# A change to a kernel

A Trainium2 kernel in Tile. Each change is traced through the code before it is run; then its result is given, and at the end why.

## The inputs

From the reference program:

~~~python
D_MODEL = 1024
BATCH = 1
SEQ = 1024
DEPTH = 1
DEC_BATCH = 8
DEC_SEQ = 8
PAST_LEN = 8192
PAGE_SIZE = 128
EPS = 1e-6
POOL_WINDOWS = (2, 4, 8, 16)
N_POOL_GROUPS = len(POOL_WINDOWS)
D_POOL = D_MODEL // 2
POOL_GROUP = D_POOL // N_POOL_GROUPS
POOL_BUF = max(POOL_WINDOWS) - 1
SSM_EXPAND = 2
D_INNER = SSM_EXPAND * D_MODEL
HEAD_DIM = 64
N_HEADS = D_INNER // HEAD_DIM
N_BC_GROUPS = 4
HEADS_PER_GROUP = N_HEADS // N_BC_GROUPS
D_STATE = 128
CONV_W = 4
D_XBC = D_INNER + 2 * N_BC_GROUPS * D_STATE
CHUNK = 128
N_BRANCH = 2
SPLITS = (D_POOL, 2 * D_POOL, 2 * D_POOL + D_INNER, 2 * D_POOL + D_INNER + D_XBC,
          2 * D_POOL + D_INNER + D_XBC + N_HEADS)
IN_COLS = 2 * D_POOL + D_INNER + D_XBC + N_HEADS + N_BRANCH * D_MODEL
kernel_name = "pool_ssd_gated_hybrid_step"
_drawn_inputs = setup_inputs
def setup_inputs(seed: int = 0) -> dict:
    key = jax.random.key(seed)
    ks = jax.random.split(key, 24)
    nrm = lambda k, shape, s: jax.random.normal(k, shape, jnp.float32) * s
    dt0 = jnp.exp(jax.random.uniform(ks[13], (DEPTH, N_HEADS), jnp.float32, np.log(1e-3), np.log(1e-1)))
    return {
        "x_prompt": nrm(ks[0], (BATCH, SEQ, D_MODEL), 1.0),
        "x_sample": nrm(ks[1], (DEC_BATCH, DEC_SEQ, D_MODEL), 1.0),
        "state_pool": nrm(ks[2], (DEPTH, DEC_BATCH, POOL_BUF, D_POOL), 1.0),
        "state_conv": nrm(ks[3], (DEPTH, DEC_BATCH, CONV_W - 1, D_XBC), 1.0),
        "state_ssm": nrm(ks[4], (DEPTH, DEC_BATCH, N_HEADS, HEAD_DIM, D_STATE), 0.5),
        "c_prompt": nrm(ks[5], (BATCH, D_MODEL), 1.0),
        "c_sample": nrm(ks[6], (DEC_BATCH, D_MODEL), 1.0),
        "w_ada": nrm(ks[7], (DEPTH, D_MODEL, 3 * D_MODEL), 0.5 * D_MODEL ** -0.5),
        "b_ada": nrm(ks[8], (DEPTH, 3 * D_MODEL), 0.02),
        "norm_g": 1.0 + nrm(ks[9], (DEPTH, D_MODEL), 0.05),
        "w_in": nrm(ks[10], (DEPTH, D_MODEL, IN_COLS), D_MODEL ** -0.5),
        "conv_w": nrm(ks[11], (DEPTH, CONV_W, D_XBC), CONV_W ** -0.5),
        "conv_b": nrm(ks[12], (DEPTH, D_XBC), 0.02),
        "dt_bias": dt0 + jnp.log(-jnp.expm1(-dt0)),
        "a_log": jnp.log(jax.random.uniform(ks[14], (DEPTH, N_HEADS), jnp.float32, 1.0, 16.0)),
        "d_skip": 1.0 + nrm(ks[15], (DEPTH, N_HEADS), 0.1),
        "ssm_norm_g": 1.0 + nrm(ks[16], (DEPTH, D_INNER), 0.05),
        "pool_w": nrm(ks[17], (DEPTH, N_POOL_GROUPS, POOL_GROUP, POOL_GROUP), POOL_GROUP ** -0.5),
        "pool_scale": 1.0 + nrm(ks[18], (DEPTH, D_POOL), 0.1),
        "w_pool_out": nrm(ks[19], (DEPTH, D_POOL, D_MODEL), D_POOL ** -0.5),
        "w_ssm_out": nrm(ks[20], (DEPTH, D_INNER, D_MODEL), D_INNER ** -0.5),
        "w_o": nrm(ks[21], (DEPTH, D_MODEL, D_MODEL), D_MODEL ** -0.5),
        "final_g": 1.0 + nrm(ks[22], (D_MODEL,), 0.05),
    }
def setup_inputs(seed=0):
    import zlib
    import numpy as np
    out = dict(_drawn_inputs(seed))
    spreads = {}
    factors = {'d_skip': 8.0, 'ssm_norm_g': 7.011, 'pool_scale': 5.987}
    for name, (base, spread) in spreads.items():
        noise = np.random.default_rng([zlib.crc32(name.encode()), seed]).standard_normal(out[name].shape)
        drawn = base * np.exp(spread * noise) if base else spread * noise
        out[name] = __import__('jax').numpy.asarray(drawn.astype(out[name].dtype))
    for name, factor in factors.items():
        out[name] = (out[name] * factor).astype(out[name].dtype)
    return out
~~~

## The kernel

This version passes the check below. Parts that the changes do not touch are left out, as marked.

~~~python
from contextlib import ExitStack
import concourse.bass as bass
import concourse.tile as tile
from concourse import mybir
from concourse.masks import make_identity
from concourse._compat import with_exitstack
F32 = mybir.dt.float32
F32R = mybir.dt.float32r
AF = mybir.ActivationFunctionType
ALU = mybir.AluOpType
PSUM = bass.MemoryType.PSUM
# ... lines 12 to 17 stand in the diff
KT = D // P
SEQ = 1024
NB = 8
NS = 64
T = SEQ + NS
DI = 2048
NH = 32
NG = 4
DP = 512
DX = 3072
CH = 128
NC = SEQ // CH
EPS = 1e-6
C_UP, C_ZP, C_Z, C_X, C_DT, C_G = 0, 512, 1024, 3072, 6144, 6176
BLK = ((0, 384), (384, 384), (768, 320))
# ... lines 33 to 40 left out
):
    nc = tc.nc
    uid = [0]
    def nm(s):
        uid[0] += 1
        return f"{s}_{uid[0]}"
    cp = ctx.enter_context(tc.tile_pool(name="cp", bufs=1))
    hp = ctx.enter_context(tc.tile_pool(name="hp", bufs=16))
    gp = ctx.enter_context(tc.tile_pool(name="gp", bufs=13))
    wp = ctx.enter_context(tc.tile_pool(name="wp", bufs=3))
    sm = ctx.enter_context(tc.tile_pool(name="sm", bufs=2))
    dr = ctx.enter_context(tc.tile_pool(name="dr", bufs=1, space=DRAM))
    psA = ctx.enter_context(tc.tile_pool(name="psA", bufs=3, space=PSUM))
    psB = ctx.enter_context(tc.tile_pool(name="psB", bufs=5, space=PSUM))
    sp_cm = tc.tile_pool(name="sp", bufs=2)
    sp = sp_cm.__enter__()
    def G(shape, dt=F32):
        return gp.tile(shape, dt, tag="G", name=nm("G"))
    def H(shape, dt=F32R):
        return hp.tile(shape, dt, tag="H", name=nm("H"))
    def R(shape=(P, T), dt=F32):
        return sp.tile(list(shape), dt, tag="rp", name=nm("rp"), bufs=3)
    def PB():
        return psB.tile([P, 512], F32, tag="ps", name=nm("ps"))
    def PA():
        return psA.tile([P, 512], F32, tag="mm", name=nm("mm"))
    def const(shape, name, dt=F32):
        return cp.tile(shape, dt, tag=name, name=name)
    load = nc.sync.dma_start
    store_ = nc.scalar.dma_start
    mm = nc.tensor.matmul
    act = nc.scalar.activation
    V = nc.vector
    ident = const([P, P], "ident")
# ... lines 75 to 90 left out
    eps = const([P, 1], "eps")
# ... lines 92 to 98 left out
    va = sp.tile([120, P], F32, tag="va", name="va", bufs=2)
    vb = sp.tile([44, P], F32, tag="va", name="vb", bufs=2)
# ... lines 101 to 103 left out
    store_(vb[40:44, :], pool_scale[0].rearrange("(m p) -> m p", p=P))
    act(c9, c9, AF.Silu)
    scT = const([P, KT, NB + 1], "scT")
    scs = const([P, KT, 2, NB + 1], "scs", F32R)
    ps = PB()
    for k in range(KT):
        nc.tensor.transpose(ps[:, k * 9:k * 9 + 9], c9[:, k * P:(k + 1) * P], ident[:9, :9])
    V.tensor_copy(scT, ps[:, :72].rearrange("p (k b) -> p k b", b=9))
    V.tensor_copy(scs[:, :, 0, :], scT)
    V.tensor_tensor(scs[:, :, 1, :], scT, scs[:, :, 0, :].bitcast(F32), ALU.subtract)
    vT = const([P, 44], "vT")
    ps = PB()
    nc.tensor.transpose(ps[:, :44], vb, ident[:44, :44])
# ... lines 117 to 148 stand in the diff
        pv = ps[:, :144].rearrange("p (j a b) -> p j a b", a=2, b=9)
        mh_ = md[:, 8 * half:8 * half + 8, :]
        V.tensor_tensor(mh_, pv[:, :, 0, :], vT[:, 8 * half:8 * half + 8].unsqueeze(2).to_broadcast([P, 8, 9]), ALU.add)
# ... lines 152 to 199 stand in the diff
            ps = PA()
            for k in range(nk):
                hi, lo = w[k // 4]
                a, b = hi[:, k % 4, :ncols], lo[:, k % 4, :ncols]
                mm(ps[:ncols, :n], a, rh[k][:, o:o + n], start=(k == 0), stop=False)
                mm(ps[:ncols, :n], a, rl[k][:, o:o + n], start=False, stop=False)
                mm(ps[:ncols, :n], b, rh[k][:, o:o + n], start=False, stop=(k == nk - 1))
            with tc.high_priority(PRI):
# ... lines 208 to 215 stand in the diff
        load(dtb[:, 0:1], dt_bias[0].rearrange("(h o) -> h o", o=1))
        for hh in range(2):
            load(Dv[64 * hh:64 * hh + 64, :], d_skip[0].rearrange("(m h) -> h m", h=2)[hh].partition_broadcast(64),
                 allow_slow_non_contiguous=True)
# ... lines 220 to 225 stand in the diff
    acs_d = dr.tile([NH, T], F32, tag="acs_d", name="acs_d")
    E_d = dr.tile([NH, T], F32, tag="E_d", name="E_d")
    dtT = sp.tile([P, 9, NH], F32, tag="dtT", name="dtT", bufs=1)
    acT = sp.tile([P, 9, NH], F32, tag="acT", name="acT", bufs=1)
    wdT = sp.tile([P, 9, NH], F32, tag="wdT", name="wdT", bufs=1)
    wd3 = sp.tile([96, 2, NH], F32, tag="wd3", name="wd3", bufs=1)
    blk3 = sp.tile([96, 4], F32, tag="blk3", name="blk3", bufs=1)
# ... lines 233 to 240 stand in the diff
        F = 9 * NH
        ps = PB()
        V.memset(ps[NS:, 8 * NH:F], 0.0)
        for c in range(9):
            n = P if c < 8 else NS
            nc.tensor.transpose(ps[:n, c * NH:(c + 1) * NH], s[:, c * P:c * P + n], ident[:NH, :NH])
        def tmp(tag, bufs):
            return sp.tile([P, 512], F32, tag=tag, name=nm(tag), bufs=bufs)[:, :F]
        x = tmp("xd", 2)
        V.tensor_copy(x, ps[:, :F])
        r, e, q, s2, p = tmp("xd", 2), tmp("xw", 1), tmp("h0", 2), tmp("h0", 2), tmp("hT", 1)
        V.tensor_scalar(r, x, 0.0, None, ALU.max)
        act(e, x, AF.Abs)
# ... lines 254 to 267 left out
            act(A, A, AF.Exp)
        a = q
        V.scalar_tensor_tensor(a.rearrange("p (c h) -> p c h", h=NH), dtT, -1.0,
                               A.unsqueeze(1).to_broadcast([P, 9, NH]), ALU.mult, ALU.mult)
        pa = PB()
        mm(pa[:, :256], mask, a[:, :256], start=True, stop=True)
        mm(pa[:NS, 256:F], maskS.rearrange("p b i -> p (b i)"), a[:NS, 256:F], start=True, stop=True)
        pt = PB()
        mm(pt[:, :256], ones, a[:, :256], start=True, stop=True)
        mm(pt[:NS, 256:F], blkS, a[:NS, 256:F], start=True, stop=True)
        ac = acT.rearrange("p c h -> p (c h)")
        wd = wdT.rearrange("p c h -> p (c h)")
        for n, f in ((P, slice(0, 256)), (NS, slice(256, F))):
# ... lines 281 to 291 stand in the diff
            cs = range(c0, min(c0 + 4, 9))
            n = sum(P if c < 8 else NS for c in cs)
            ps = PB()
            for c in cs:
                m = P if c < 8 else NS
# ... lines 297 to 303 stand in the diff
    def pool_loads():
        load(pwt, pool_w[0].rearrange("g c d -> c g d"))
        load(new_pool_s[0, :, 0:7, :], state_pool[0, :, 8:15, :])
    ph_, pl_, yp_ = [None] * 4, [None] * 4, [None] * 4
# ... lines 308 to 314 stand in the diff
            def done(o, n, ps):
                e = min(o + n, SEQ) - o
                act(up[:, 15 + o:15 + o + e], ps[:, :e], AF.Copy)
                if e < n:
                    act(us[:, :, 15:23], ps[:, e:n].rearrange("p (b t) -> p b t", t=8), AF.Copy)
            yield done
            V.memset(up[:, 0:15], 0.0)
            ps = PB()
            nc.tensor.transpose(ps[:, :120], stp, ident[:120, :120])
            V.tensor_copy(us[:, :, 0:15], ps[:, :120].rearrange("p (b t) -> p b t", t=15))
            u64 = sp.tile([P, NB, 8], F32, tag="hT", name=nm("u64"), bufs=1)
            nc.gpsimd.tensor_copy(u64, us[:, :, 15:23])
            ps = PB()
            nc.tensor.transpose(ps[:15, :P], up[:, SEQ:SEQ + 15], ident)
            nc.tensor.transpose(ps[:NS, P:2 * P], u64.rearrange("p b t -> p (b t)"), ident)
            o15 = sp.tile([NS, 2, P], F32, tag="xw", name=nm("o15"), bufs=1)
# ... lines 331 to 340 left out
                bv = sp.tile([P, NB, 23], F32, tag="hst", name=nm("bv"))
# ... lines 342 to 345 left out
            d = G([P, T])
            V.scalar_tensor_tensor(d[:, :SEQ], a[:, 15:], 1.0 / wn, up[:, 15:], ALU.mult, ALU.subtract)
            e = sm.tile([P, 15], F32, tag="edge", name=nm("edge"), bufs=1)
            V.tensor_tensor(e[:, :wn - 1], a[:, 15:15 + wn - 1], rc[:, :wn - 1], ALU.mult)
            V.tensor_tensor(d[:, :wn - 1], e[:, :wn - 1], up[:, 15:15 + wn - 1], ALU.subtract)
            V.scalar_tensor_tensor(d[:, SEQ:].rearrange("p (b t) -> p b t", t=8), av[:, :, 15:], 1.0 / wn,
                                   us[:, :, 15:], ALU.mult, ALU.subtract)
            y = G([P, T])
            for o, n in BLK:
                ps = PB()
                mm(ps[:, :n], pwt[:, gi, :], d[:, o:o + n], start=True, stop=True)
                act(y[:, o:o + n], ps[:, :n], AF.Copy, scale=pscl[:, gi:gi + 1])
            yp_[gi] = y
# ... lines 359 to 365 stand in the diff
            y = yp_[gi]
            V.tensor_tensor(y, y, sz, ALU.mult)
            hi, lo = G([P, T], F32R), G([P, T], F32R)
            act(hi, y, AF.Copy)
            V.tensor_tensor(lo, y, hi.bitcast(F32), ALU.subtract)
            ph_[gi], pl_[gi] = hi, lo
        return run
    def projected(f):
        def run(w):
            it = f(w)
            done = next(it)
            proj(w, done)
            for _ in it:
# ... lines 379 to 391 stand in the diff
            pass
        for x in its:
            pass
    gs_d = [dr.tile([P, T], F32, tag=f"gs{m}", name=f"gs{m}") for m in range(8)]
    m1_d = [dr.tile([P, T], F32, tag=f"m1{m}", name=f"m1{m}") for m in range(8)]
    P_d = [dr.tile([P, T], F32, tag=f"P{m}", name=f"P{m}") for m in range(8)]
    def P_unit(m):
        def run(w):
            pt = G([P, T])
            def done(o, n, ps):
                act(pt[:, o:o + n], ps[:, :n], AF.Copy)
            gemm(w, ph_, pl_, 4, done)
            store_(P_d[m], pt)
        return run
    def gpool_unit(m):
        def run(w):
            pt = R()
            load(pt, P_d[m])
            sg = G([P, T])
            def done(o, n, ps):
                act(sg[:, o:o + n], ps[:, :n], AF.Sigmoid)
                nc.gpsimd.tensor_tensor(pt[:, o:o + n], pt[:, o:o + n], sg[:, o:o + n], ALU.mult)
            proj(w, done)
            store_(m1_d[m], pt)
        return run
    def gssm_unit(m):
        def run(w):
            sg = G([P, T])
            def done(o, n, ps):
                act(sg[:, o:o + n], ps[:, :n], AF.Sigmoid)
            proj(w, done)
# ... lines 423 to 440 stand in the diff
            rp = R([P, 3 + SEQ])
            rsm = sm.tile([P, NB, 11], F32, tag="rsm", name=nm("rsm"), bufs=2)
            V.memset(rp[:, 0:3], 0.0)
            stc = sm.tile([24, P], F32, tag="stc", name=nm("stc"), bufs=2)
            load(stc, state_conv[0, :, :, mc * P:(mc + 1) * P].rearrange("b t c -> (b t) c"))
            ps = PB()
            nc.tensor.transpose(ps[:, :24], stc, ident[:24, :24])
            act(rsm[:, :, 0:3], ps[:, :24].rearrange("p (b t) -> p b t", t=3), AF.Copy)
            def done(o, n, ps):
                e = min(o + n, SEQ) - o
                act(rp[:, 3 + o:3 + o + e], ps[:, :e], AF.Copy)
                if e < n:
                    act(rsm[:, :, 3:11], ps[:, e:n].rearrange("p (b t) -> p b t", t=8), AF.Copy)
            proj(w, done)
            t27 = sm.tile([P, 27], F32, tag="t27", name=nm("t27"), bufs=2)
            nc.gpsimd.tensor_copy(t27[:, 0:3], rp[:, SEQ:SEQ + 3])
            nc.gpsimd.tensor_copy(t27[:, 3:27].rearrange("p (b t) -> p b t", t=3), rsm[:, :, 8:11])
            ps = PB()
            nc.tensor.transpose(ps[:27, :P], t27, ident)
            o27 = sm.tile([27, P], F32, tag="o27", name=nm("o27"), bufs=2)
            act(o27, ps[:27, :P], AF.Copy)
            store_(new_conv_p[0, 0, :, mc * P:(mc + 1) * P], o27[0:3])
            store_(new_conv_s[0, :, :, mc * P:(mc + 1) * P], o27[3:27])
            d = G([P, T])
            dv = d[:, SEQ:].rearrange("p (b t) -> p b t", t=8)
            V.tensor_scalar(d[:, :SEQ], rp[:, 0:SEQ], cvT[:, mc:mc + 1], cvT[:, 96 + mc:97 + mc], ALU.mult, ALU.add)
            V.tensor_scalar(dv, rsm[:, :, 0:8], cvT[:, mc:mc + 1], cvT[:, 96 + mc:97 + mc], ALU.mult, ALU.add)
            for k in range(1, 4):
                cw = cvT[:, 24 * k + mc:24 * k + mc + 1]
                V.scalar_tensor_tensor(d[:, :SEQ], rp[:, k:k + SEQ], cw, d[:, :SEQ], ALU.mult, ALU.add)
                V.scalar_tensor_tensor(dv, rsm[:, :, k:k + 8], cw, dv, ALU.mult, ALU.add)
            act(d, d, AF.Silu)
            store(d)
        return run
    xt_ = [None] * 16
# ... lines 476 to 480 left out
    hst = [None] * NG
    def ssd_chunk(g, c):
        S = P if c < NC else NS
        o = c * P
        Bf, Cf = Bt_[g], Ct_[g]
        dec = sp.tile([P, 8, P], F32, tag="dec", name=nm("dec"))
        load(dec[:S, :, :S], acs_d[8 * g:8 * g + 8, o:o + S].partition_broadcast(S))
        if c > 0:
            E2 = sp.tile([P, 4, P], F32, tag="E2", name=nm("E2"))
            for hh in range(2):
                load(E2[64 * hh:64 * hh + 64, :, :S],
                     E_d[8 * g:8 * g + 8, o:o + S].rearrange("(q h) t -> h q t", h=2)[hh].partition_broadcast(64))
        px = PB()
        for q in range(4):
            nc.tensor.transpose(px[:S, q * P:(q + 1) * P], xt_[4 * g + q][:, o:o + S], ident)
        pxv = px[:S].rearrange("p (h d) -> p h d", d=64)
        xd = sp.tile([P, 8, 64], F32, tag="xd", name=nm("xd"))
        V.tensor_tensor(xd[:S], pxv, dtT[:S, c, 8 * g:8 * g + 8].unsqueeze(2).to_broadcast([S, 8, 64]), ALU.mult)
        if c < NC:
            xw = sp.tile([P, 8, 64], F32, tag="xw", name=nm("xw"), bufs=1)
            nc.gpsimd.tensor_tensor(xw, xd, wdT[:, c, 8 * g:8 * g + 8].unsqueeze(2).to_broadcast([P, 8, 64]), ALU.mult)
# ... lines 502 to 509 stand in the diff
        V.tensor_tensor(cb[:S, :S], pc[:S, :S],
                        mask[:S, :S] if c < NC else maskS.rearrange("p b i -> p (b i)"), ALU.mult)
        for h in range(8):
            V.tensor_scalar(dec[:S, h, :S], dec[:S, h, :S], acT[:S, c, 8 * g + h:8 * g + h + 1], 0.0,
                            ALU.subtract, ALU.min)
        act(dec[:S, :, :S], dec[:S, :, :S], AF.Exp)
        V.tensor_tensor(dec[:S, :, :S], dec[:S, :, :S], cb[:S, :S].unsqueeze(1).to_broadcast([S, 8, S]), ALU.mult)
        pi = PB()
        for h in range(8):
            q, hh = divmod(h, 2)
            mm(pi[64 * hh:64 * hh + 64, q * S:(q + 1) * S], xd[:S, h, :], dec[:S, h, :S], start=True, stop=True)
        if c == NC:
            pn = PB()
            rep = R([P, 5, 2, 3, 32])
            for q in range(5):
                src = xt_[4 * g + q] if q < 4 else Bf
                nc.gpsimd.tensor_copy(rep[:, q], src[:, o:o + S].rearrange("p (a i) -> p a i", i=32)
                                      .unsqueeze(2).to_broadcast([P, 2, 3, 32]))
            for hf in range(2):
                px = PB()
                for q in range(4):
                    nc.tensor.transpose(px[:96, q * P:(q + 1) * P], rep[:, q, hf].rearrange("p a i -> p (a i)"), ident)
                pb = PB()
                nc.tensor.transpose(pb[:96, :P], rep[:, 4, hf].rearrange("p a i -> p (a i)"), ident)
                xs = sp.tile([P, 8, 64], F32, tag="xw", name=nm("xs"), bufs=1)
                V.tensor_tensor(xs[:96], px[:96].rearrange("p (h d) -> p h d", d=64),
                                wd3[:, hf, 8 * g:8 * g + 8].unsqueeze(2).to_broadcast([96, 8, 64]), ALU.mult)
                xh = sp.tile([P, 512], F32R, tag="yt", name=nm("xh"), bufs=1)
# ... lines 538 to 540 left out
                bx = sp.tile([P, P], F32R, tag="bt", name=nm("bx"))
                act(bx[:96], pb[:96, :P], AF.Copy)
                V.tensor_tensor(bx[32:64], pb[32:64, :P], bx[32:64].bitcast(F32), ALU.subtract)
                Bb = sp.tile([P, 4, P], F32R, tag="dec", name=nm("Bb"))
                V.tensor_tensor(Bb[:96], bx[:96].bitcast(F32).unsqueeze(1).to_broadcast([96, 4, P]),
                                blk3.unsqueeze(2).to_broadcast([96, 4, P]), ALU.mult)
                for q in range(4):
                    if q % 2 == 0:
                        yield
                    h0 = sp.tile([P, 4, P], F32, tag="h0", name=nm("h0"), bufs=2)
# ... lines 551 to 555 left out
                    hT = sp.tile([P, 512], F32, tag="hT", name=nm("hT"), bufs=1)
# ... lines 557 to 561 left out
                    pu = PB()
# ... lines 563 to 568 left out
        elif c > 0:
            pn = PB()
            for q in range(4):
                mm(pn[:, q * S:(q + 1) * S], hst[g][:, q * P:(q + 1) * P], Cf[:, o:o + S], start=True, stop=True)
        if c > 0:
            t = sp.tile([P, 4, P], F32, tag="yt", name=nm("yt"), bufs=1)
            V.tensor_tensor(t[:, :, :S], pn[:, :4 * S].rearrange("p (q i) -> p q i", i=S), E2[:, :, :S], ALU.mult)
            V.tensor_tensor(t[:, :, :S], pi[:, :4 * S].rearrange("p (q i) -> p q i", i=S), t[:, :, :S], ALU.add)
            ysrc = [t[:, q, :S] for q in range(4)]
        else:
            ysrc = [pi[:, q * S:(q + 1) * S] for q in range(4)]
        for q in range(4):
            xm = xt_[4 * g + q][:, o:o + S]
# ... lines 582 to 588 stand in the diff
            else:
                nc.gpsimd.tensor_tensor(hn.rearrange("p (h d) -> p h d", d=64), hst[g].rearrange("p (h d) -> p h d", d=64),
                                Elb[:, c, 8 * g:8 * g + 8].unsqueeze(2).to_broadcast([P, 8, 64]), ALU.mult)
                V.tensor_tensor(hn, hn, pu, ALU.add)
            hst[g] = hn
            if c == NC - 1:
                pt = PB()
                for q in range(4):
                    nc.tensor.transpose(pt[:, q * P:(q + 1) * P], hn[:, q * P:(q + 1) * P], ident)
                fo = sp.tile([P, 4, P], F32, tag="h0", name=nm("fo"), bufs=2)
                act(fo, pt.rearrange("p (q n) -> p q n", n=P), AF.Copy)
                store_(new_ssm_p[0, 0, 8 * g:8 * g + 8].rearrange("(q h) p n -> (h p) q n", h=2), fo)
    SPILL = (0, 1)
    mpool = []
    def M(shape=(P, T), dt=F32):
        return mpool[0].tile(list(shape), dt, tag="m", name=nm("m"))
    y_d = {m: dr.tile([P, T], F32, tag=f"y{m}", name=f"y{m}") for g in SPILL for m in range(4 * g, 4 * g + 4)}
    def spill(g):
        if g in SPILL:
# ... lines 608 to 615 stand in the diff
            if y is None:
                y = R()
# ... lines 618 to 624 stand in the diff
                act(sq_acc, y, AF.Square)
# ... lines 626 to 631 stand in the diff
    def Pu(m):
        return (lambda: prep(w_pool_out[0, :, m * P:(m + 1) * P], 4), P_unit(m))
    def gpo(m):
        return (wcols(C_G + m * P), gpool_unit(m))
    def gss(m):
        return (wcols(C_G + D + m * P), gssm_unit(m))
    def zt(m):
        return (wcols(C_Z + m * P), z_unit(m))
    def group(g):
        o = []
        for q in range(4):
            mc = 4 * g + q
            o.append((wcols(C_X + mc * P), conv_unit(mc, put(xt_, mc))))
        o.append((wcols(C_X + (16 + g) * P), conv_unit(16 + g, put(Bt_, g))))
        o.append((wcols(C_X + (20 + g) * P), conv_unit(20 + g, put(Ct_, g))))
        return o
    def plain(f):
        return (None, lambda w: f())
    def ssd_list(g):
        l = []
        for c in (0, 1, 2, 3, 8, 4, 5, 6, 7):
            it = ssd_chunk(g, c)
            l += [plain(lambda it=it: next(it, None))] * (5 if c == NC else 1)
        l.append(plain(lambda: spill(g)))
        return l
    def weave(main, side):
        out, j = [], 0
        for i, u in enumerate(main):
            out.append(u)
            e = (i + 1) * len(side) // len(main)
            out += side[j:e]
            j = e
        return out
# ... lines 665 to 681 stand in the diff
    units += weave(gt[10:16] + group(3), ssd_list(2))
# ... lines 683 to 694 stand in the diff
                nxt += 1
            done_w += 1
# ... lines 697 to 721 stand in the diff
        mt = M()
        load(mt, m1_d[m])
        pss = [PA() for _ in BLK]
        for k in KO:
            hi, lo = w[k // 4]
            a, b = hi[:, k % 4, :], lo[:, k % 4, :]
            for bi, (o, n) in enumerate(BLK):
# ... lines 729 to 739 stand in the diff
            c = slice(half * 512, half * 512 + 512)
            raw = wp.tile([P, 512], F32, tag="raw", name=nm("raw"), bufs=RAW)
            load(raw, w_o[0, k * P:(k + 1) * P, c])
# ... lines 743 to 753 stand in the diff
    load(fg, final_g.partition_broadcast(P))
    gp_ = M((P, D))
    load(gp_, gate_d[0:1, :].squeeze(0).partition_broadcast(P))
    gsm = M((P, D))
    for b in range(NB):
        load(gsm[8 * b:8 * b + 8, :], gate_d[b + 1:b + 2, :].squeeze(0).partition_broadcast(8))
    sso = const([P, 9], "sso")
    for i in range(9):
        n = P if i < 8 else NS
        xt = M((P, D))
        load(xt[:n], x_prompt[0, i * P:(i + 1) * P, :] if i < 8 else x_sample.rearrange("b t d -> (b t) d"))
        gt = gp_ if i < 8 else gsm
# ... lines 766 to 772 stand in the diff
                mm(ps[:n], mhk, wo[k][1][:, s], start=False, stop=False)
                mm(ps[:n], mlk, wo[k][0][:, s], start=False, stop=(k == 7))
            V.tensor_tensor(r[:n, s], ps[:n], gt[:n, s], ALU.mult)
        V.tensor_tensor(r[:n], r[:n], xt[:n], ALU.add)
        act(xt[:n], r[:n], AF.Square, accum_out=sso[:n, i:i + 1])
        act(sso[:n, i:i + 1], sso[:n, i:i + 1], AF.Sqrt, bias=eps[:n], scale=1.0 / D)
        V.reciprocal(sso[:n, i:i + 1], sso[:n, i:i + 1])
        V.scalar_tensor_tensor(r[:n], r[:n], sso[:n, i:i + 1], fg[:n], ALU.mult, ALU.mult)
        store_(y_prompt[0, i * P:(i + 1) * P, :] if i < 8 else y_sample.rearrange("b t d -> (b t) d"), r[:n])
_INS = ['x_prompt', 'x_sample', 'state_pool', 'state_conv', 'state_ssm', 'c_prompt', 'c_sample', 'w_ada', 'b_ada',
        'norm_g', 'w_in', 'conv_w', 'conv_b', 'dt_bias', 'a_log', 'd_skip', 'ssm_norm_g', 'pool_w', 'pool_scale',
        'w_pool_out', 'w_ssm_out', 'w_o', 'final_g']
# ... lines 785 to 787 left out
def kernel(**inputs):
# ... lines 789 to 793 left out
    for name in _INS:
        a = _np.ascontiguousarray(inputs[name])
        arrays[f"in_{name}"] = a
        args.append(nc.dram_tensor(f"in_{name}", a.shape, mybir.dt.from_np(a.dtype), kind="ExternalInput").ap())
    for i, (shape, dtype) in enumerate(_OUTS):
        dt = mybir.dt.from_np(_np.dtype(dtype))
        args.append(nc.dram_tensor(f"out_{i}", shape, dt, kind="ExternalOutput").ap())
# ... lines 801 to 804 left out
~~~

## The check

Each version is built for the chip and then run in the instruction-level simulator with its race detector on. The run must end, and the outputs must be finite and agree with the reference within bounds. A version can fail by a data race, a semaphore race, a deadlock, NaN or inf, wrong values, a read of memory that it has not written, or a refusal by the build. The simulator fills memory that was never written with NaN and refuses most reads of bytes that still belong to an earlier tile. Tile gives a tile its slot at its first write; tiles of one tag take their slots in the order in which the code first writes them, while other ready work may be reordered; a deadlock over slots is found when the kernel is built.

## Change 1, to the kernel above

~~~diff
--- before.py
+++ after.py
@@ -12,6 +12,10 @@
 DRAM = bass.MemoryType.DRAM
 PRI = 0
 RAW = 3
+FC = 1
+YPOOL = (13, 1, 5)
+YF = 3
+POOL_LO = (1, 4)
 TCKW = dict(schedule_with_timeline_sim=True)
 P = 128
 D = 1024
@@ -117,32 +121,91 @@
     V.tensor_copy(vT, ps[:, :44])
     V.tensor_scalar(vT[:, 8:16], vT[:, 8:16], 1.0, None, ALU.add)
     pscl = vT[:, 40:44]
-    pm = [PA(), PA(), PA(), PB()]
-    for k in range(KT):
-        for half in range(2):
-            wa = H([P, D], F32)
-            load(wa, w_ada[0, k * P:(k + 1) * P, half * D:(half + 1) * D])
-            hi = sp.tile([P, D], F32R, tag="dec", name=nm("ah"))
-            lo = R([P, D], F32R)
-            act(hi, wa, AF.Copy)
-            (nc.gpsimd if k % 3 == 2 and half else V).tensor_tensor(lo, wa, hi.bitcast(F32), ALU.subtract)
-            for q in range(2):
-                for ps_ in (hi, lo):
-                    mm(pm[2 * half + q][:18, :], scs[:, k].rearrange("p a b -> p (a b)"), ps_[:, q * 512:q * 512 + 512],
-                       start=(k == 0 and ps_ is hi), stop=(k == KT - 1 and ps_ is lo))
+    def prep(src, nk, ncols=P, first=0):
+        out = [None] * (nk // 4)
+        with tc.high_priority(PRI):
+          for k0 in [(k + first) % nk for k in range(0, nk, 4)]:
+            raw = wp.tile([P, 4, P], F32, tag="raw", name=nm("raw"), bufs=RAW)
+            load(raw[:, :, :ncols], src[k0 * P:(k0 + 4) * P, :].rearrange("(k p) c -> p k c", p=P))
+            hi = wp.tile([P, 4, P], F32R, tag="whi", name=nm("whi"), bufs=4)
+            lo = wp.tile([P, 4, P], F32R, tag="wlo", name=nm("wlo"), bufs=4)
+            act(hi[:, :, :ncols], raw[:, :, :ncols], AF.Copy)
+            nc.gpsimd.tensor_tensor(lo[:, :, :ncols], raw[:, :, :ncols], hi[:, :, :ncols].bitcast(F32), ALU.subtract)
+            out[k0 // 4] = (hi, lo)
+        return out
+    def wcols(c0, n=P):
+        return lambda: prep(w_in[0, :, c0:c0 + n], KT, n)
     xr = []
     ss = const([P, 9], "ss")
     rs = const([P, 9], "rs")
-    for i in range(9):
+    hh_ = [None] * KT
+    hl_ = [None] * KT
+    def x_load(i):
         n = P if i < 8 else NS
         xt = G([P, D])
         load(xt[:n], x_prompt[0, i * P:(i + 1) * P, :] if i < 8 else x_sample.rearrange("b t d -> (b t) d"))
         xr.append((xt, n))
+    def x_norm(g3):
+        for i in range(3 * g3, 3 * g3 + 3):
+            xt, n = xr[i]
+            sqj = G([P, D])
+            act(sqj[:n], xt[:n], AF.Square, accum_out=ss[:n, i:i + 1])
+            act(rs[:n, i:i + 1], ss[:n, i:i + 1], AF.Sqrt, bias=eps[:n], scale=1.0 / D)
+            V.reciprocal(rs[:n, i:i + 1], rs[:n, i:i + 1])
+            V.tensor_scalar(xt[:n], xt[:n], rs[:n, i:i + 1], None, ALU.mult)
+    def x_turn(g3, k):
+        px = PB()
+        c = 0
+        for i in range(3 * g3, 3 * g3 + 3):
+            xt, n = xr[i]
+            nc.tensor.transpose(px[:, c:c + n], xt[:n, k * P:(k + 1) * P], ident[:n, :n])
+            c += n
+        return px
+    for i in range(3):
+        x_load(i)
+    wraw = {}
+    for k in range(KT):
+        for half in range(2):
+            wraw[k, half] = H([P, D], F32)
+            load(wraw[k, half], w_ada[0, k * P:(k + 1) * P, half * D:(half + 1) * D])
+    x_norm(0)
+    x0 = []
+    for k in range(KT):
+        px = x_turn(0, k)
+        w = BLK[0][1]
+        tag = ("xd", "xd", "hst", "hst", "xw", "yt", "h0", "h0")[k]
+        x0.append(sp.tile([P, 512], F32, tag=tag, name=nm("x0"), bufs=1 if tag in ("xw", "yt") else 2))
+        if k % 2:
+            act(x0[k][:, :w], px[:, :w], AF.Copy)
+        else:
+            V.tensor_copy(x0[k][:, :w], px[:, :w])
+    pm = [PA(), PA(), PA(), PB()]
+    for k in range(KT):
+        for half in range(2):
+            raw = wraw[k, half]
+            sub = (nc.gpsimd if k in POOL_LO and half else V).tensor_tensor
+            if half:
+                parts = [(wp.tile([P, 512], F32R, tag="whi", name=nm("ah"), bufs=4),
+                          wp.tile([P, 512], F32R, tag="wlo", name=nm("al"), bufs=4), q * 512) for q in range(2)]
+            else:
+                parts = [(sp.tile([P, D], F32R, tag="dec", name=nm("ah")), R([P, D], F32R), 0)]
+            for hi, lo, c in parts:
+                w = hi.shape[1]
+                act(hi, raw[:, c:c + w], AF.Copy)
+                sub(lo, raw[:, c:c + w], hi.bitcast(F32), ALU.subtract)
+                for q in range(0, w, 512):
+                    j = 2 * half + (c + q) // 512
+                    for ps_ in (hi, lo):
+                        mm(pm[j][:18, :], scs[:, k].rearrange("p a b -> p (a b)"), ps_[:, q:q + 512],
+                           start=(k == 0 and ps_ is hi), stop=(k == KT - 1 and ps_ is lo))
+    w_first = [wcols(C_UP + 3 * P)(), wcols(C_ZP + 3 * P)()]
+    for i in range(3, 9):
+        x_load(i)
     md = const([P, 16, 9], "md")
     for half in range(2):
         m18 = G([18, D])
         V.tensor_copy(m18[:, 0:512], pm[2 * half][:18, :])
-        act(m18[:, 512:1024], pm[2 * half + 1][:18, :], AF.Copy)
+        m18_ins = act(m18[:, 512:1024], pm[2 * half + 1][:18, :], AF.Copy)
         ps = PB()
         for j in range(KT):
             nc.tensor.transpose(ps[:, j * 18:j * 18 + 18], m18[:, j * P:(j + 1) * P], ident[:18, :18])
@@ -152,48 +215,26 @@
         V.tensor_tensor(mh_, pv[:, :, 1, :], mh_, ALU.add)
         if half:
             V.tensor_tensor(mh_, mh_, vT[:, 16:24].unsqueeze(2).to_broadcast([P, 8, 9]), ALU.mult)
-    hh_ = [H([P, T]) for k in range(KT)]
-    hl_ = [H([P, T]) for k in range(KT)]
     def h_group(g3):
-        tiles = range(3 * g3, 3 * g3 + 3)
-        sqj = sp.tile([P, D], F32, tag="dec", name=nm("sqj"))
-        for i in tiles:
-            xt, n = xr[i]
-            act(sqj[:n], xt[:n], AF.Square, accum_out=ss[:n, i:i + 1])
-            act(rs[:n, i:i + 1], ss[:n, i:i + 1], AF.Sqrt, bias=eps[:n], scale=1.0 / D)
-            V.reciprocal(rs[:n, i:i + 1], rs[:n, i:i + 1])
-            V.tensor_scalar(xt[:n], xt[:n], rs[:n, i:i + 1], None, ALU.mult)
         o, w = BLK[g3]
         e = min(o + w, SEQ) - o
         for k in range(KT):
-            px = PB()
-            c = 0
-            for i in tiles:
-                xt, n = xr[i]
-                nc.tensor.transpose(px[:, c:c + n], xt[:n, k * P:(k + 1) * P], ident[:n, :n])
-                c += n
-            t = sp.tile([P, 512], F32, tag=("h0", "xd")[k % 2], name=nm("ht"))
-            V.tensor_scalar(t[:, :e], px[:, :e], md[:, 8 + k, 0:1], md[:, k, 0:1], ALU.mult, ALU.add)
+            if g3:
+                src = x_turn(g3, k)
+                t = sp.tile([P, 512], F32, tag=("h0", "xd")[k % 2], name=nm("ht"))
+            else:
+                src = t = x0[k]
+            V.tensor_scalar(t[:, :e], src[:, :e], md[:, 8 + k, 0:1], md[:, k, 0:1], ALU.mult, ALU.add)
             if e < w:
                 ts_ = t[:, e:w].rearrange("p (b i) -> p b i", i=8)
-                V.tensor_tensor(ts_, px[:, e:w].rearrange("p (b i) -> p b i", i=8),
+                V.tensor_tensor(ts_, src[:, e:w].rearrange("p (b i) -> p b i", i=8),
                                 md[:, 8 + k, 1:9].unsqueeze(2).to_broadcast([P, NB, 8]), ALU.mult)
                 V.tensor_tensor(ts_, ts_, md[:, k, 1:9].unsqueeze(2).to_broadcast([P, NB, 8]), ALU.add)
+            if hh_[k] is None:
+                hh_[k], hl_[k] = H([P, T]), H([P, T])
             act(hh_[k][:, o:o + w], t[:, :w], AF.Copy)
             (nc.gpsimd if k % 3 == 2 else V).tensor_tensor(
                 hl_[k][:, o:o + w], t[:, :w], hh_[k][:, o:o + w].bitcast(F32), ALU.subtract)
-    def prep(src, nk, ncols=P):
-        out = []
-        with tc.high_priority(PRI):
-          for k0 in range(0, nk, 4):
-            raw = wp.tile([P, 4, P], F32, tag="raw", name=nm("raw"), bufs=RAW)
-            load(raw[:, :, :ncols], src[k0 * P:(k0 + 4) * P, :].rearrange("(k p) c -> p k c", p=P))
-            hi = wp.tile([P, 4, P], F32R, tag="whi", name=nm("whi"), bufs=4)
-            lo = wp.tile([P, 4, P], F32R, tag="wlo", name=nm("wlo"), bufs=4)
-            act(hi[:, :, :ncols], raw[:, :, :ncols], AF.Copy)
-            nc.gpsimd.tensor_tensor(lo[:, :, :ncols], raw[:, :, :ncols], hi[:, :, :ncols].bitcast(F32), ALU.subtract)
-            out.append((hi, lo))
-        return out
     def gemm(w, rh, rl, nk, done, ncols=P, blocks=(0, 1, 2)):
         for bi in blocks:
             o, n = BLK[bi]
@@ -208,8 +249,6 @@
                 done(o, n, ps)
     def proj(w, done, ncols=P):
         gemm(w, hh_, hl_, KT, done, ncols)
-    def wcols(c0, n=P):
-        return lambda: prep(w_in[0, :, c0:c0 + n], KT, n)
     def late_loads():
         load(va[0:96, :], conv_w[0].rearrange("k (m p) -> (k m) p", p=P))
         load(va[96:120, :], conv_b[0].rearrange("(m p) -> m p", p=P))
@@ -220,6 +259,7 @@
         ps = PB()
         nc.tensor.transpose(ps[:, :120], va, ident[:120, :120])
         V.tensor_copy(cvT, ps[:, :120])
+    sq_acc = cp.tile([P, T], F32, tag="sqacc", name="sqacc")
     dtb = const([NH, 2], "dtb")
     Dv = const([P, 16], "Dv")
     cvT = sp.tile([P, 120], F32, tag="cvT", name="cvT", bufs=1)
@@ -233,8 +273,12 @@
     for rr in range(3):
         nc.gpsimd.tensor_copy(blk3[32 * rr:32 * rr + 32], blk[:32, 0:4])
     Elb = sp.tile([P, NC, NH], F32, tag="Elb", name="Elb", bufs=1)
+    h_group(0)
+    with tc.issue_after(m18_ins.ins):
+        x_norm(1)
+    x_norm(2)
     def dt_unit(w):
-        s = G([NH, T])
+        s = R([NH, T])
         def done(o, n, ps):
             act(s[:, o:o + n], ps[:NH, :n], AF.Identity, bias=dtb[:, 0:1])
         proj(w, done, NH)
@@ -281,11 +325,15 @@
             V.tensor_copy(ac[:n, f], pa[:n, f])
             V.tensor_tensor(wd[:n, f], pt[:n, f], ac[:n, f], ALU.subtract)
             act(wd[:n, f], wd[:n, f], AF.Exp)
+        sel3 = sp.tile([NS, 2, 3, 32], F32, tag="hst", name="sel3")
+        for hf in range(2):
+            nc.gpsimd.tensor_copy(sel3[:, hf], ident[:NS, 32 * hf:32 * hf + 32].unsqueeze(1).to_broadcast([NS, 3, 32]))
         wdt = tmp("yt", 1)[:NS, :NH]
         V.tensor_tensor(wdt, wdT[:NS, 8, :], dtT[:NS, 8, :], ALU.mult)
+        ps = PB()
         for hf in range(2):
-            for rr in range(3):
-                store_(wd3[32 * rr:32 * rr + 32, hf, :], wdt[32 * hf:32 * hf + 32, :])
+            mm(ps[:96, hf * NH:(hf + 1) * NH], sel3[:, hf].rearrange("p r i -> p (r i)"), wdt, start=True, stop=True)
+        V.tensor_copy(wd3.rearrange("p a h -> p (a h)"), ps[:96, :2 * NH])
         act(Elb.rearrange("p c h -> p (c h)"), pt[:, :256], AF.Exp)
         at = s
         for c0 in range(0, 9, 4):
@@ -297,7 +345,7 @@
                 nc.tensor.transpose(ps[:NH, (c - c0) * P:(c - c0) * P + m], acT[:m, c, :], ident[:m, :m])
             V.tensor_copy(at[:, c0 * P:c0 * P + n], ps[:NH, :n])
         store_(acs_d, at)
-        E = G([NH, T])
+        E = sq_acc[:NH]
         act(E, at, AF.Exp)
         store_(E_d, E)
     pwt = sp.tile([P, 4, P], F32, tag="E2", name="pwt")
@@ -308,7 +356,7 @@
     def u_unit(gi, pj=None):
         def run(w):
             L = gi + 1
-            up = G([P, 15 + SEQ])
+            up = R([P, 15 + SEQ])
             us = sp.tile([P, NB, 23], F32, tag="yt", name=nm("us"), bufs=1)
             stp = sm.tile([120, P], F32, tag="stc", name=nm("stp"), bufs=2)
             load(stp, state_pool[0, :, :, gi * P:(gi + 1) * P].rearrange("b t c -> (b t) c"))
@@ -359,7 +407,7 @@
         return run
     def zp_unit(gi):
         def run(w):
-            sz = G([P, T])
+            sz = R()
             def done(o, n, ps):
                 act(sz[:, o:o + n], ps[:, :n], AF.Silu)
             yield done
@@ -379,13 +427,14 @@
                 pass
         return run
     def first_unit(w):
-        it = u_unit(0)(None)
+        it = u_unit(3)(None)
         done = next(it)
-        its = zp_unit(0)(None)
+        its = zp_unit(3)(None)
         done2 = next(its)
         pend_w = [(w[0], done), (w[1], done2)]
         for bi in range(3):
-            h_group(bi)
+            if bi:
+                h_group(bi)
             for wt, dn in pend_w:
                 gemm(wt, hh_, hl_, KT, dn, blocks=(bi,))
         for x in it:
@@ -423,18 +472,41 @@
             store_(gs_d[m], sg)
         return run
     gate_d = dr.tile([NB + 1, D], F32, tag="gate_d", name="gate_d")
-    def gate_unit():
-        pg = [PB(), PB()]
-        for k in range(KT):
-            wg = G([P, D])
-            load(wg, w_ada[0, k * P:(k + 1) * P, 2 * D:3 * D])
+    gate_r = dr.tile([2 * NB + 2, D], F32, tag="gate_r", name="gate_r")
+    pg = []
+    def gate_w(k):
+        out = []
+        for half in range(2):
+            raw = wp.tile([P, 512], F32, tag="raw", name=nm("raw"), bufs=RAW)
+            load(raw, w_ada[0, k * P:(k + 1) * P, 2 * D + half * 512:2 * D + half * 512 + 512])
+            hi = wp.tile([P, 512], F32R, tag="whi", name=nm("whi"), bufs=4)
+            lo = wp.tile([P, 512], F32R, tag="wlo", name=nm("wlo"), bufs=4)
+            act(hi, raw, AF.Copy)
+            nc.gpsimd.tensor_tensor(lo, raw, hi.bitcast(F32), ALU.subtract)
+            out.append((hi, lo))
+        return out
+    def gate_part(k):
+        def run(w):
+            if k == 0:
+                pg.extend([PB(), PB()])
+            a = scs[:, k].rearrange("p a b -> p (a b)")
             for half in range(2):
-                mm(pg[half][:9, :], scT[:, k, :], wg[:, half * 512:half * 512 + 512], start=(k == 0), stop=(k == KT - 1))
-        bg = G([NB + 1, D])
+                mm(pg[half][:18, :], a, w[half][0], start=(k == 0), stop=False)
+                mm(pg[half][:18, :], a, w[half][1], start=False, stop=(k == KT - 1))
+            if k == KT - 1:
+                gate_end()
+        return (lambda: gate_w(k), run)
+    def gate_end():
+        g18 = G([2 * NB + 2, D])
+        for half in range(2):
+            act(g18[:, half * 512:half * 512 + 512], pg[half][:18, :], AF.Copy)
+        store_(gate_r, g18)
+        bg, ga, gb = G([NB + 1, D]), G([NB + 1, D]), G([NB + 1, D])
         load(bg, b_ada[0, 2 * D:3 * D].partition_broadcast(NB + 1))
-        for half in range(2):
-            s = slice(half * 512, half * 512 + 512)
-            V.tensor_tensor(bg[:, s], bg[:, s], pg[half][:9, :], ALU.add)
+        load(ga, gate_r[0:NB + 1, :])
+        load(gb, gate_r[NB + 1:2 * NB + 2, :])
+        nc.gpsimd.tensor_tensor(ga, ga, gb, ALU.add)
+        nc.gpsimd.tensor_tensor(bg, bg, ga, ALU.add)
         store_(gate_d, bg)
     def conv_unit(mc, store):
         def run(w):
@@ -502,8 +574,15 @@
         if c < NC:
             pb = PB()
             nc.tensor.transpose(pb[:S, :P], Bf[:, o:o + S], ident)
-            bt = sp.tile([P, P], F32, tag="bt", name=nm("bt"))
-            act(bt[:S], pb[:S, :P], AF.Copy)
+            bth = sp.tile([P, P], F32R, tag="bt", name=nm("bth"))
+            btl = sp.tile([P, P], F32R, tag="va", name=nm("btl"), bufs=2)
+            act(bth, pb[:, :P], AF.Copy)
+            V.tensor_tensor(btl, pb[:, :P], bth.bitcast(F32), ALU.subtract)
+            xh_ = sp.tile([P, 512], F32R, tag="hT", name=nm("xwh"), bufs=1)
+            xl_ = sp.tile([P, 512], F32R, tag="h0", name=nm("xwl"), bufs=2)
+            xwf = xw.rearrange("p h d -> p (h d)")
+            act(xh_, xwf, AF.Copy)
+            nc.gpsimd.tensor_tensor(xl_, xwf, xh_.bitcast(F32), ALU.subtract)
         pc = PB()
         mm(pc[:S, :S], Bf[:, o:o + S], Cf[:, o:o + S], start=True, stop=True)
         cb = sp.tile([P, P], F32, tag="cb", name=nm("cb"))
@@ -582,7 +661,9 @@
             V.scalar_tensor_tensor(xm, xm, Dv[:, 4 * g + q:4 * g + q + 1], ysrc[q], ALU.mult, ALU.add)
         if c < NC:
             pu = PB()
-            mm(pu, bt, xw.rearrange("p h d -> p (h d)"), start=True, stop=True)
+            mm(pu, bth, xh_, start=True, stop=False)
+            mm(pu, btl, xh_, start=False, stop=False)
+            mm(pu, bth, xl_, start=False, stop=True)
             hn = sp.tile([P, 512], F32, tag="hst", name=nm("hst"))
             if c == 0:
                 act(hn, pu, AF.Copy)
@@ -608,8 +689,8 @@
             for m in range(4 * g, 4 * g + 4):
                 store_(y_d[m], xt_[m])
                 xt_[m] = None
-    sq_acc = cp.tile([P, T], F32, tag="sqacc", name="sqacc")
     v_d = {m: dr.tile([P, T], F32, tag=f"v{m}", name=f"v{m}") for m in y_d}
+    last = [None]
     def z_unit(m):
         def run(w):
             y = xt_[m]
@@ -618,7 +699,7 @@
                 load(y, y_d[m])
             sz = G([P, T])
             def done(o, n, ps):
-                act(sz[:, o:o + n], ps[:, :n], AF.Silu)
+                last[0] = act(sz[:, o:o + n], ps[:, :n], AF.Silu)
             proj(w, done)
             V.tensor_tensor(y, y, sz, ALU.mult)
             if m == 0:
@@ -626,6 +707,8 @@
             else:
                 act(sz, y, AF.Square)
                 nc.gpsimd.tensor_tensor(sq_acc, sq_acc, sz, ALU.add)
+            if m in YPOOL:
+                nc.gpsimd.tensor_scalar(y, y, vT[:, 24 + m:25 + m], None, ALU.mult)
             if m in v_d:
                 store_(v_d[m], y)
         return run
@@ -665,17 +748,19 @@
     def close_sp():
         sp_cm.__exit__(None, None, None)
         mpool.append(ctx.enter_context(tc.tile_pool(name="mp", bufs=12)))
-    units = [plain(pool_loads), (lambda: [wcols(C_UP)(), wcols(C_ZP)()], first_unit)]
-    for gi in range(1, 4):
+    units = [(lambda: w_first, first_unit), plain(pool_loads)]
+    for gi in (2, 1, 0):
         units.append((wcols(C_UP + gi * P), projected(u_unit(gi))))
         units.append((wcols(C_ZP + gi * P), projected(zp_unit(gi))))
+        if gi == 2:
+            units.append(plain(late_loads))
         if gi == 1:
-            units.append(plain(late_loads))
-        if gi == 2:
             units.append((wcols(C_DT, NH), dt_unit))
-    units += [Pu(m) for m in range(8)]
-    units += group(0)
-    units.append(plain(gate_unit))
+    g0 = group(0)
+    units += g0[:FC]
+    for m in range(8):
+        units += [Pu(m), gate_part(m)]
+    units += g0[FC:]
     gt = [gpo(m) for m in range(8)] + [gss(m) for m in range(8)]
     units += weave(gt[0:5] + group(1), ssd_list(0))
     units += weave(gt[5:10] + group(2), ssd_list(1))
@@ -683,12 +768,16 @@
     units += weave([zt(m) for m in range(12)], ssd_list(3))
     units.append(plain(close_sp))
     units += [zt(m) for m in range(12, 16)]
+    def wso(m):
+        return prep(w_ssm_out[0, :, m * P:(m + 1) * P], 16, first=8)
     AHEAD = 1
     pend = {}
     widx = [i for i, u in enumerate(units) if u[0] is not None]
     nxt = 0
     done_w = 0
     for i, (pf, run) in enumerate(units):
+        if i == len(units) - 1:
+            ws = wso(0)
         if pf is not None:
             while nxt < len(widx) and nxt <= done_w + AHEAD:
                 pend[widx[nxt]] = units[widx[nxt]][0]()
@@ -697,25 +786,39 @@
             run(pend.pop(i))
         else:
             run(None)
+    yh, yl = [None] * 16, [None] * 16
+    KO = list(range(8, 16)) + list(range(8))
+    for m in v_d:
+        xt_[m] = M()
+        load(xt_[m], v_d[m])
+    def y_split(j):
+        m = KO[j]
+        hi, lo = H([P, T]), (M(dt=F32R) if m in (5, 6, 7) else G([P, T], F32R))
+        g = vT[:, 24 + m:25 + m]
+        if m in YPOOL:
+            act(hi, xt_[m], AF.Copy)
+            nc.gpsimd.tensor_tensor(lo, xt_[m], hi.bitcast(F32), ALU.subtract)
+        else:
+            act(hi, xt_[m], AF.Copy, scale=g)
+            V.scalar_tensor_tensor(lo, xt_[m], g, hi.bitcast(F32), ALU.mult, ALU.subtract)
+        yh[m], yl[m] = hi, lo
+    for j in range(YF):
+        y_split(j)
+    with tc.issue_after(last[0].ins):
+        for j in range(YF, 16):
+            y_split(j)
     rstd = sq_acc
     for o, n in BLK:
         ps = PB()
         mm(ps[:, :n], ones, sq_acc[:, o:o + n], start=True, stop=True)
         act(rstd[:, o:o + n], ps[:, :n], AF.Sqrt, bias=eps, scale=1.0 / DI)
-    V.reciprocal(rstd, rstd)
-    yh, yl = [None] * 16, [None] * 16
-    KO = list(range(8, 16)) + list(range(8))
-    for m in KO:
-        if m in v_d:
-            xt_[m] = M()
-            load(xt_[m], v_d[m])
-        hi, lo = H([P, T]), (M(dt=F32R) if m in (5, 6, 7) else G([P, T], F32R))
-        act(hi, xt_[m], AF.Copy, scale=vT[:, 24 + m:25 + m])
-        V.scalar_tensor_tensor(lo, xt_[m], vT[:, 24 + m:25 + m], hi.bitcast(F32), ALU.mult, ALU.subtract)
-        yh[m], yl[m] = hi, lo
+    for o in range(0, T, P):
+        V.reciprocal(rstd[:, o:min(o + P, T)], rstd[:, o:min(o + P, T)])
     ms = []
     for m in range(8):
-        w = prep(w_ssm_out[0, :, m * P:(m + 1) * P], 16)
+        if m:
+            ws = wso(m)
+        w = ws
         r = M()
         load(r, gs_d[m])
         nc.gpsimd.tensor_tensor(r, r, rstd, ALU.mult)
@@ -729,11 +832,16 @@
                 mm(pss[bi][:, :n], a, yh[k][:, o:o + n], start=(k == KO[0]), stop=False)
                 mm(pss[bi][:, :n], a, yl[k][:, o:o + n], start=False, stop=False)
                 mm(pss[bi][:, :n], b, yh[k][:, o:o + n], start=False, stop=(k == KO[-1]))
+        sv = M() if m < 7 else None
         for bi, (o, n) in enumerate(BLK):
-            V.tensor_tensor(r[:, o:o + n], pss[bi][:, :n], r[:, o:o + n], ALU.mult)
+            src = pss[bi][:, :n]
+            if m < 7:
+                src = sv[:, o:o + n]
+                act(src, pss[bi][:, :n], AF.Copy)
+            V.tensor_tensor(r[:, o:o + n], src, r[:, o:o + n], ALU.mult)
             V.tensor_tensor(mt[:, o:o + n], mt[:, o:o + n], r[:, o:o + n], ALU.add)
         ms.append(mt)
-    wo = []
+    wo, mh, ml = [], [], []
     for k in range(8):
         hi, lo = H([P, D]), (G([P, D], F32R) if k < 5 else M((P, D), F32R))
         for half in range(2):
@@ -743,11 +851,10 @@
             act(hi[:, c], raw, AF.Copy)
             V.tensor_tensor(lo[:, c], raw, hi[:, c].bitcast(F32), ALU.subtract)
         wo.append((hi, lo))
-    mh, ml = [], []
-    for k in range(8):
         hi, lo = H([P, T]), G([P, T], F32R)
-        act(hi, ms[k], AF.Copy)
-        V.tensor_tensor(lo, ms[k], hi.bitcast(F32), ALU.subtract)
+        for o, n in (BLK if k == 7 else ((0, T),)):
+            act(hi[:, o:o + n], ms[k][:, o:o + n], AF.Copy)
+            V.tensor_tensor(lo[:, o:o + n], ms[k][:, o:o + n], hi[:, o:o + n].bitcast(F32), ALU.subtract)
         mh.append(hi)
         ml.append(lo)
     fg = M((P, D))
@@ -766,7 +873,7 @@
         r = M((P, D))
         for half in range(2):
             s = slice(half * 512, half * 512 + 512)
-            ps = PA()
+            ps = PB()
             for k in range(8):
                 mhk, mlk = mh[k][:, i * P:i * P + n], ml[k][:, i * P:i * P + n]
                 mm(ps[:n], mhk, wo[k][0][:, s], start=(k == 0), stop=False)
~~~

### Trace

1. The diff, in order.
   - Constants `FC`, `YPOOL`, `YF`, `POOL_LO`.
   - `prep` and `wcols` move up, and `prep` gains `first`.
   - x loading is split into `x_load`, `x_norm`, `x_turn`. `wraw` takes 16 H tiles. `x0` takes tags xd, hst, xw, yt, h0.
   - The ada loop uses tags dec, rp, whi, wlo. `w_first` is prepared early.
   - `h_group` reads `x0` for group 0 and makes `hh_`, `hl_` late.
   - `sq_acc` moves up, and `E` becomes `sq_acc[:NH]`. dt's `s` and u's `up` become R tiles, and so does zp's `sz`.
   - `wd3` is built by matmul with `sel3`.
   - `first_unit` runs `u_unit(3)` and `zp_unit(3)`.
   - The gate becomes eight `gate_part` units through DRAM `gate_r`.
   - The ssd state update is split into hi/lo, with tags bt, va, hT, h0.
   - `z_unit` gains a gpsimd scale. The unit list is reordered.
   - Also changed: `wso`, `y_split`, `sv`, the wo/mh interleave, and final PB instead of PA.

2. Do H slots suffice at the start? `hp` has 16 bufs, and `wraw` fills 16 (8 k, 2 halves). The next H first writes are `hh_[k], hl_[k] = H([P, T]), H([P, T])` inside `h_group(0)`. They need `md`, which needs every `pm` matmul, so all of `wraw` has been read by then. Closed.

3. The ada split.
   - For half 0, `w = hi.shape[1]` is 1024, so q = 0, 512 and j = 0, 1.
   - For half 1, w = 512 and c = 0, 512, so j = 2, 3.
   - Each bank gets its start at k=0 hi and its stop at k=7 lo. The four banks are three PA and one PB, all distinct.
   - `x0` writes columns 0:384, and `h_group(0)` has w = 384, e = 384, so only written columns are read.
   - Tags for k = 0..7 take xd twice, hst twice, xw, yt, and h0 twice, matching bufs 2, 2, 1, 1, 2. Closed.

4. G slots. `c9`, three x tiles, three `sqj`, six x tiles and one `m18` make 14. Each `m18` needs one slot back, and `c9` and the `sqj` tiles are released after their own last use, the x0..x2 tiles after the `x_turn(0, k)` reads. `issue_after(m18_ins.ins)` only orders `x_norm(1)` behind an instruction that does not depend on it. Closed.

5. `w_first` holds 4 whi and 4 wlo. At i=0 the while loop calls `units[0][0]()`, which returns `w_first`, and then the next unit's `prep`, whose hi tiles wait for the matmuls of `first_unit`. `first_unit` takes no whi slot, so there is no cycle.

6. R slots in `first_unit`. `up` and `sz` are both R and live together, out of 3. Do the window-sum levels take R too? Their allocation lies in left-out lines, so no verdict rests on it.

7. What does `first_unit` read, and who wrote it?
   - The new list starts `units = [(lambda: w_first, first_unit), plain(pool_loads)]`, where the old one had `units = [plain(pool_loads), ...]`.
   - The driver loop at i=0 prefetches only `widx` entries (those whose first element is not None). `plain` gives None, so `pool_loads` is not called there.
   - At i=0 it runs `run(pend.pop(i))`, which is `first_unit(w_first)`.
   - `first_unit` takes `it = u_unit(3)(None)`, calls `next(it)`, does the three block trips (bi = 0, 1, 2), then `for x in it: pass`. This runs the rest of `u_unit(3)` to its end.
   - That body has `for o, n in BLK:` with `mm(ps[:, :n], pwt[:, gi, :], d[:, o:o + n], start=True, stop=True)`. Its first trip is gi = 3, o = 0, n = 384, reading `pwt[:, 3, :]`.

8. Who writes `pwt` before that? It is made by `pwt = sp.tile([P, 4, P], F32, tag="E2", name="pwt")`, which writes nothing. The only printed write is `load(pwt, pool_w[0].rearrange("g c d -> c g d"))` in `pool_loads`. The only printed call of that function is the unit at i = 1, recorded after all of `first_unit`.

9. Could the scheduler bring the load forward? Dependencies follow the order in which accesses are recorded. A matmul recorded before the load has no write to wait on, and the later load is a write after a read, which must wait for the matmul. The tile also gets its slot at its first write, so at the matmul `pwt` has no written bytes under that name. The three matmuls of gi = 3 therefore read unwritten memory on every schedule. Units gi = 2, 1, 0 run after the load and are fine.

10. Does the generator's yield postpone the matmul past `pool_loads`? The one printed yield in `u_unit` is `yield done`, ahead of the matmul. `first_unit` exhausts the generator itself, so a further yield would not postpone it either. Finding stands.

11. The `wd3` matmul. `sel3` row r has a one at column i of copy rr where r = 32·hf + i. The output row 32·rr + i is `wdt[32·hf + i]`, which is what the old stores gave. Both matmuls have start=True in one bank, but at disjoint columns and with no accumulation. Closed.

12. The gate.
    - `pg` takes two of five PB from part 0 to part 7. Rows 0:9 carry the hi activations and rows 9:18 the lo ones, and the sum goes through `gate_r`, which is stored before it is loaded.
    - `act(g18...)` reads PSUM on ScalarE, and the gpsimd adds have only SBUF operands, as the Trainium skill's PSUM page requires. Closed.

13. The ssd split. `bth`, `btl`, `xh_`, `xl_` are whole tiles, written under c < NC with S = 128. The `pu` matmuls run start, middle, stop. `E = sq_acc[:NH]` is finished with before z m=0 writes `sq_acc` whole. Closed.

14. The tail.
    - `prep(first=8)` visits 8, 12, 0, 4 and files them at 2, 3, 0, 1.
    - M slots at m=6 are 3 lo, 6 ms, `r`, `mt`, `sv`, which is 12. At m=7 they are 3, 7, `r`, `mt`, again 12, as bufs allows.
    - For YPOOL, y is scaled after its square is taken and is not scaled again in `y_split`. Closed.

15. Weighing. The R-slot question of step 6 stays open on unseen lines. The `pwt` read of steps 7 to 10 is certain on every schedule and occurs in the first unit. It is a read of memory that nothing has written, met before any output could be compared. NaN would be its downstream effect, but the read itself should be reported first. The forecast is a failure by an unwritten read of `pwt`.

Verdict before the run: it reads memory that it has not written, or goes out of bounds (chance of passing: 4 in 100).

### Result

The version read memory that it had not written, or went out of bounds.

~~~text
RuntimeError: Attempt to read data for sbuf tensor pwt_566 (id: 153) accessed memory that's uninitialized
~~~

## Trying a fix

Steps 7 to 9 already found this fault. The message names `pwt_566` (id 153), the tile made as `pwt`: the matmul on `pwt[:, 3, :]` in `first_unit` is recorded before the load. The repair records `pool_loads` first again, as the old list did.

~~~diff
--- before.py
+++ after.py
@@ -749,5 +749,5 @@
         sp_cm.__exit__(None, None, None)
         mpool.append(ctx.enter_context(tc.tile_pool(name="mp", bufs=12)))
-    units = [(lambda: w_first, first_unit), plain(pool_loads)]
+    units = [plain(pool_loads), (lambda: w_first, first_unit)]
     for gi in (2, 1, 0):
         units.append((wcols(C_UP + gi * P), projected(u_unit(gi))))
~~~

With the load recorded before `first_unit`, each read of `pwt` waits for a write that covers all four groups. `plain` prefetches nothing, so the weight order stays and `w_first` is still taken for `first_unit`. `pwt` now takes its E2 slot earlier, but E2 has two and no printed line used one before it. The build already accepted the other slots. The risk left is a later unwritten read, race or wrong value that the early stop hid. Chance of passing: 88 in 100.

The patched version passed the check.

The run confirms that the patched version passes the check; it was not run on a chip. The patch cures the fault, since the load is again the recorded producer of `pwt`. It gives up one part of the change, the place of `pool_loads` behind `first_unit`. The load of `pwt` alone could be recorded ahead of the unit list instead, leaving the `new_pool_s` copy second; no run tested that.

## Why change 1 failed

The rule is the check's own: most reads, this matmul's among them, need memory already written; and Tile draws its dependencies from the order in which accesses are recorded. In the kernel before the change, `plain(pool_loads)` was the first unit, and that order protected the same matmul lines. A chip would be harmed too (not run): by the code, the array would multiply by whatever bytes lay in that slot, and the last pool group's result feeds the outputs.

The trace in hindsight. The forecast was right. Steps 7 to 10 decided it, and they hold. Recounted: 16 `wraw` tiles against 16 H slots; 1 + 3 + 3 + 6 + 1 = 14 G tiles before the second `m18`, `c9` included; 4 `whi` tiles in `w_first`; 3 + 6 + 3 and 3 + 7 + 2 M tiles at m=6 and m=7, both 12. Step 6 left the R slots open on left-out lines; the patched version's pass settles that doubt for the build and the simulator, since it keeps those tiles. Steps 8 and 10 speak of printed lines, and the message bears out that no left-out line supplied the write in time.

To carry over. When a change reorders a list of units, follow each tile written by a moved unit to its first reader, and check that the write is still recorded earlier, including inside a unit that drains another unit's generator.
